# A change to a kernel

A Trainium2 kernel in Tile. Each change is traced through the code before it is run; then its result is given, and at the end why.

## The inputs

From the reference program:

~~~python
D_MODEL = 1024
BATCH = 1
SEQ = 1024
DEPTH = 1
MIX_WIDTH = D_MODEL
N_MIXERS = 4
GROUP_WIDTH = MIX_WIDTH // N_MIXERS
ATT_HEADS = 4
ATT_VDIM = GROUP_WIDTH // ATT_HEADS
ATT_QK = ATT_VDIM // 2
Q_BLOCK = 128
CONV_WIDTH = 31
CONV_GROUPS = 4
FNET_GROUPS = 4
SGU_CHUNK = 128
SGU_GROUPS = 4
D_FF = 4 * D_MODEL
EPS = 1e-6
A_COLS = 3 * GROUP_WIDTH
B_COLS = 2 * GROUP_WIDTH
C_COLS = GROUP_WIDTH
D_COLS = 2 * GROUP_WIDTH
IN_COLS = A_COLS + B_COLS + C_COLS + D_COLS
kernel_name = "hybrid_parallel_mixer_encoder"
_first_inputs = setup_inputs
_narrow_inputs = setup_inputs
~~~

The reference program's inputs, by name, type and shape:

~~~text
x: float32 [1, 1024, 1024]
norm1_g: float32 [1, 1024]
w_in: float32 [1, 1024, 2048]
lam_q1: float32 [1, 32]
lam_k1: float32 [1, 32]
lam_q2: float32 [1, 32]
lam_k2: float32 [1, 32]
subln_g: float32 [1, 64]
conv_dw_w: float32 [1, 31, 256]
conv_dw_b: float32 [1, 256]
conv_ln_g: float32 [1, 256]
conv_ln_b: float32 [1, 256]
conv_pw_w: float32 [1, 256, 256]
conv_pw_b: float32 [1, 256]
fnet_w: float32 [1, 4, 64, 64]
fnet_b: float32 [1, 256]
sgu_ln_g: float32 [1, 256]
sgu_ln_b: float32 [1, 256]
sgu_w: float32 [1, 4, 128, 128]
sgu_b: float32 [1, 4, 128]
w_out: float32 [1, 1024, 1024]
norm2_g: float32 [1, 1024]
w_up: float32 [1, 1024, 4096]
w_down: float32 [1, 4096, 1024]
final_g: float32 [1024]
~~~

## The kernel

This version passes the check below.

~~~python
import math
from contextlib import ExitStack
import numpy as np
import concourse.bass as bass
import concourse.tile as tile
from concourse import mybir
from concourse.masks import make_identity
F32 = mybir.dt.float32
F32R = mybir.dt.float32r
BF16 = mybir.dt.bfloat16
AF = mybir.ActivationFunctionType
ALU = mybir.AluOpType
AX = mybir.AxisListType
PSUM = bass.MemoryType.PSUM
DRAM = bass.MemoryType.DRAM
P = 128
S = 1024
D = 1024
NB = 8
HEADS = 4
TAPS = 31
PAD = 15
DFF = 4096
EPS = 1e-6
SCALE = 32 ** -0.5
LAM_INIT = 0.8 - 0.6 * math.exp(-0.3 * 0)
HALF = math.sqrt(0.5)
NVEC = 77
class Trunk:
    def __init__(self, ctx, tc, io):
        self.tc, self.nc, self.io = tc, tc.nc, io
        self.sb = ctx.enter_context(tc.tile_pool(name="sb", bufs=1))
        self.ps = ctx.enter_context(tc.tile_pool(name="ps", bufs=1, space=PSUM))
        self.dr = ctx.enter_context(tc.tile_pool(name="dr", bufs=1, space=DRAM))
        self.n = 0
        self.turn = 0
        self.wturn = 0
        self.shared = False
        self.pinned = False
        self.ticks = 0
        self.side = {}
        self.fillers = []
    def t(self, tag, shape, dt=F32, bufs=1):
        self.n += 1
        return self.sb.tile(shape, dt, tag=tag, name=f"{tag}_{self.n}", bufs=bufs)
    def big(self):
        self.n += 1
        return self.ps.tile([P, 1024], F32, tag="big", name=f"big_{self.n}", bufs=2)
    def sm(self, tag="tr"):
        self.n += 1
        return self.ps.tile([P, 512], F32, tag=tag, name=f"{tag}_{self.n}", bufs=2 if tag == "tr" else 1)
    def bank(self, tags):
        self.turn += 1
        return self.sm(tags[self.turn % len(tags)])
    def small(self, w, bufs=8):
        return self.t(f"c{w}", [P, w], F32, bufs=bufs)
    def at(self, tick, *fns):
        self.side.setdefault(tick, []).extend(fns)
    def tick(self):
        for f in self.side.pop(self.ticks, []):
            f()
        self.ticks += 1
    def fill(self, n=1):
        for _ in range(n):
            if self.fillers:
                self.fillers.pop(0)()
    def mm(self, *a, **k):
        self.tc.keep_in_program_order(self.nc.tensor.matmul(*a, **k))
    def tr(self, out, in_):
        self.tc.keep_in_program_order(self.nc.tensor.transpose(out, in_, self.ident))
    def split(self, src, hi, lo, eng=None):
        self.pin(self.nc.scalar.copy(hi, src))
        self.pin((eng or self.nc.vector).tensor_tensor(lo, src, hi.bitcast(F32), op=ALU.subtract))
    def pin(self, inst):
        if self.pinned:
            self.tc.keep_in_program_order(inst)
    def mm3(self, out, lh, ll, rh, rl, start, stop):
        self.mm(out, lh, rh, start=start, stop=False)
        self.mm(out, lh, rl, start=False, stop=False)
        self.mm(out, ll, rh, start=False, stop=stop)
    def power(self, out, in_, w):
        self.pin(self.nc.gpsimd.tensor_tensor(out, in_, self.mhalf[:, :w], op=ALU.pow))
    def rstd_of(self, ss, n, w=1):
        v = self.small(w)
        self.pin(self.nc.vector.tensor_scalar(v, ss, 1.0 / n, EPS, op0=ALU.mult, op1=ALU.add))
        r = self.small(w)
        self.power(r, v, w)
        return r
    def biased(self, src, b, hi, lo):
        self.nc.scalar.activation(hi, src, AF.Identity, bias=b)
        self.nc.vector.scalar_tensor_tensor(lo, src, b, hi.bitcast(F32), op0=ALU.add, op1=ALU.subtract)
    def wslots(self):
        if not self.shared:
            self.wturn ^= 1
        return [f"W{4 * self.wturn + x}" for x in range(4)]
    def weights(self, dram, j):
        slots = self.wslots()
        w, todo = [], []
        for h in range(2):
            hi = self.t(slots[h], [P, 4, 256], F32R)
            lo = self.t(slots[2 + h], [P, 4, 256], F32R)
            st = self.t("stg", [P, 4, 256], F32, bufs=3)
            self.pin(self.nc.sync.dma_start(st, dram[j, :, 4 * h:4 * h + 4, :]))
            todo.append(lambda eng=self.nc.gpsimd, st=st, hi=hi, lo=lo: self.split(st, hi, lo, eng))
            w += [(hi[:, k, :], lo[:, k, :]) for k in range(4)]
        return w, todo
    def constants(self):
        nc, io = self.nc, self.io
        self.ident = self.t("ident", [P, P])
        make_identity(nc, self.ident)
        self.mhalf = self.t("mhalf", [P, 32])
        nc.vector.memset(self.mhalf, -0.5)
        self.vec = self.t("vec", [P, NVEC])
        nc.sync.dma_start(self.vec, io["vec"])
        self.identb = self.t("identb", [P, P], BF16)
        nc.vector.tensor_copy(self.identb, self.ident)
        self.fold = self.t("fold", [P, 64])
        nc.vector.tensor_copy(self.fold[0:64], self.ident[0:64, 0:64])
        nc.vector.tensor_copy(self.fold[64:128], self.ident[64:128, 64:128])
        self.diag = self.t("diag", [P, HEADS, P], BF16)
        nc.gpsimd.dma_start(self.diag, io["diag"])
        v = self.vec
        self.dw_w = [v[:, 0:31], v[:, 31:62]]
        self.dw_b = [v[:, 62 + i:63 + i] for i in range(2)]
        self.ln_g = [v[:, 64 + i:65 + i] for i in range(2)]
        self.ln_b = [v[:, 66 + i:67 + i] for i in range(2)]
        self.pw_b = [v[:, 68 + i:69 + i] for i in range(2)]
        self.fn_b = [v[:, 70 + i:71 + i] for i in range(2)]
        self.subln = v[:, 72:73]
        self.sgu_b = [v[:, 73 + i:74 + i] for i in range(4)]
        self.qst = self.dr.tile([8, 112, S], F32, name="qst", tag="qst")
        self.kst = self.dr.tile([8, 112, S], F32, name="kst", tag="kst")
        self.vst = self.dr.tile([HEADS, P, NB, P], F32, name="vst", tag="vst")
    def bias_rows(self):
        keep = self.tc.keep_in_program_order
        for m in range(8):
            keep(self.nc.sync.dma_start(self.qst[m, 96:112, :], self.io["qbias"][m // 2]))
            keep(self.nc.sync.dma_start(self.kst[m, 96:112, :], self.io["kbias"]))
    def lam(self):
        nc, io = self.nc, self.io
        lv = self.t("lamv", [P, 4, 32])
        keep = self.tc.keep_in_program_order
        keep(nc.sync.dma_start(lv, io["lamv"].partition_broadcast(P)))
        keep(nc.vector.tensor_tensor(lv[:, 0:2, :], lv[:, 0:2, :], lv[:, 2:4, :], op=ALU.mult))
        d = self.small(2)
        nc.vector.tensor_reduce(d, lv[:, 0:2, :], axis=AX.X, op=ALU.add)
        e = self.small(2)
        nc.scalar.activation(e, d, AF.Exp)
        self.neglam = self.t("neglam", [P, 1])
        nc.vector.tensor_scalar(self.neglam, e[:, 1:2], -LAM_INIT, None, op0=ALU.add)
        nc.vector.tensor_tensor(self.neglam, self.neglam, e[:, 0:1], op=ALU.subtract)
    def norm(self, xt, xn, gain):
        nc = self.nc
        ss = self.small(1)
        self.pin(nc.scalar.activation(xn, xt, AF.Square, accum_out=ss))
        r = self.rstd_of(ss, D)
        self.pin(nc.vector.scalar_tensor_tensor(xn, xt, r, gain, op0=ALU.mult, op1=ALU.mult))
    def transposed(self, tags):
        return [[self.t(tags[2 * q + x], [P, 2, 512], F32R) for x in range(2)] for q in range(4)]
    def xb(self, x, k, tb):
        return self.xt[tb // 4][k // 2][x][:, k % 2, tb % 4 * P:tb % 4 * P + P]
    def transpose_in(self, xn, tb, qs, banks):
        pvs = [pt.rearrange("p (k t) -> p k t", k=2) for pt in banks]
        for q, pv in zip(qs, pvs):
            for i, x in enumerate(xn):
                for k in range(2):
                    c = 2 * q + k
                    self.tr(pv[:, k, i * P:(i + 1) * P], x[:, c * P:(c + 1) * P])
        ts = slice(tb % 4 * P, tb % 4 * P + 2 * P)
        for q, pv in zip(qs, pvs):
            hi, lo = self.xt[tb // 4][q]
            self.split(pv, hi[:, :, ts], lo[:, :, ts])
    def columns(self):
        w = self.ahead
        if self.groups:
            self.ahead, todo = self.weights(self.io["w_in"], self.groups.pop(0))
            for f in todo:
                f()
        return w
    def cols_transposed(self, w, j):
        out = self.big()
        cs = slice(j * P, j * P + P)
        for h in range(2):
            ts = slice(512 * h, 512 * h + 512)
            for k in range(8):
                hi, lo = self.xt[h][k // 2]
                self.mm3(out[:, ts], w[k][0][:, cs], w[k][1][:, cs], hi[:, k % 2, :], lo[:, k % 2, :], k == 0, k == 7)
                if k % 4 == 3:
                    self.tick()
        return out
    def cols_tokens(self, w, tb):
        out = self.sm()[:, 0:256]
        for k in range(8):
            self.mm3(out, self.xb(0, k, tb), self.xb(1, k, tb), w[k][0], w[k][1], k == 0, k == 7)
        return out
    def phase_x(self):
        nc, io = self.nc, self.io
        self.xt = [self.transposed([f"X{8 * h + x}" for x in range(8)]) for h in range(2)]
        xt = [self.t(f"T{tb}", [P, D]) for tb in range(NB)]
        xn = [self.t(f"T{8 + tb}", [P, D]) for tb in range(NB)]
        gain = self.t("gain", [P, D])
        self.pinned = True
        for tb in range(NB):
            self.pin(nc.sync.dma_start(xt[tb], io["x"][tb * P:(tb + 1) * P, :]))
            if tb == 1:
                self.pin(nc.sync.dma_start(gain, io["norm1_g"].partition_broadcast(P)))
                w, todo = self.weights(io["w_in"], self.groups.pop(0))
        for tb in (0, 1):
            self.norm(xt[tb], xn[tb], gain)
        todo[0]()
        for g in (0, 2, 4, 6):
            if g > 0:
                self.mixer_d_u(w, range(max(g - 3, 0), g - 1))
            pt = self.big()
            banks = [pt[:, :512], pt[:, 512:], self.sm("av"), self.sm("fl")]
            self.transpose_in(xn[g:g + 2], g, range(4), banks)
            if g == 0:
                todo[1](nc.vector)
            if g < 6:
                for tb in (g + 2, g + 3):
                    self.norm(xt[tb], xn[tb], gain)
        self.mixer_d_u(w, (5,))
        self.ahead = None
        self.columns()
        self.pinned = False
        self.mixer_d_u(w, (6, 7))
    def mixer_d_u(self, w, tbs):
        if self.ticks == 0:
            self.u = [self.t(f"T{17 + h}", [P, 4, 256]) for h in range(2)]
        for tb in tbs:
            pt = self.cols_tokens(w, tb)
            self.pin(self.nc.scalar.copy(self.u[tb // 4][:, tb % 4, :], pt))
            self.tick()
    def mixer_d_v(self):
        nc, io = self.nc, self.io
        gb = self.t("stg", [P, 2, 256], F32, bufs=3)
        nc.sync.dma_start(gb, io["sgu_gb"].partition_broadcast(P))
        w = self.columns()
        self.vh = [self.t(("T19", "T20")[h], [P, 4, 256], F32R) for h in range(2)]
        self.vl = [self.t(f"T{16 - 16 * h}", [P, 4, 256], F32R) for h in range(2)]
        dv = [self.t(f"T{7 + h}", [P, 4, 256]) for h in range(2)]
        for tb in range(NB):
            h, i = divmod(tb, 4)
            pt = self.cols_tokens(w, tb)
            nc.scalar.copy(dv[h][:, i, :], pt)
            if i == 0:
                mv = self.t("c8", [P, 2, 4], F32, bufs=8)
            st6 = self.small(6)
            nc.vector.bn_stats(st6, dv[h][:, i, :])
            nc.vector.bn_aggr(mv[:, :, i], st6)
            if i == 3:
                var = self.small(4)
                nc.vector.tensor_scalar(var, mv[:, 1, :], EPS, None, op0=ALU.add)
                r = self.small(4)
                self.power(r, var, 4)
                for x in range(4):
                    vt = dv[h][:, x, :]
                    nc.vector.tensor_scalar(vt, vt, mv[:, 0, x:x + 1], r[:, x:x + 1], op0=ALU.subtract, op1=ALU.mult)
                for x, op in enumerate((ALU.mult, ALU.add)):
                    nc.gpsimd.tensor_tensor(dv[h], dv[h], gb[:, x, :].unsqueeze(1).broadcast_to([P, 4, 256]), op=op)
                self.split(dv[h], self.vh[h], self.vl[h])
            self.tick()
    def mixer_d_load(self):
        nc, io = self.nc, self.io
        self.sguw = self.t("T15", [P, 2, 4, P], F32R)
        st = self.t("stg", [P, 4, P], F32, bufs=3)
        nc.sync.dma_start(st, io["sgu_wT"])
        self.split(st, self.sguw[:, 0], self.sguw[:, 1])
    def mixer_d_gate(self, g):
        nc = self.nc
        pt = self.bank(("av", "fl"))
        ps = pt.rearrange("p (n c) -> p n c", n=8)
        gs = slice(64 * g, 64 * g + 64)
        for h in range(2):
            self.mm3(ps[:, 4 * h:4 * h + 4, :], self.sguw[:, 0, g, :], self.sguw[:, 1, g, :],
                     self.vh[h][:, :, gs], self.vl[h][:, :, gs], True, True)
        for h in range(2):
            ug = self.u[h][:, :, gs]
            nc.vector.scalar_tensor_tensor(ug, ps[:, 4 * h:4 * h + 4, :], self.sgu_b[g], ug, op0=ALU.add, op1=ALU.mult)
    def mixer_d_out(self, c, h):
        if c == h == 0:
            tags = ["T7", "T8", "T5", "T6"]
            self.yd = [[self.t(tags[2 * i + x], [P, S], F32R) for x in range(2)] for i in range(2)]
        pt = self.bank(("av", "fl"))
        for i in range(4):
            self.tr(pt[:, i * P:(i + 1) * P], self.u[h][:, i, c * P:(c + 1) * P])
        ts = slice(512 * h, 512 * h + 512)
        self.split(pt, self.yd[c][0][:, ts], self.yd[c][1][:, ts])
    def mixer_b_cols(self):
        nc = self.nc
        w = self.columns()
        sig = [self.t(f"T{13 + c}", [P, S]) for c in range(2)]
        for c in range(2):
            g = self.cols_transposed(w, c)
            nc.scalar.activation(sig[c], g, AF.Sigmoid)
        w = self.columns()
        self.z, self.acc = [], []
        for c in range(2):
            z = self.t(f"T{1 + c}", [P, S + 2 * PAD])
            nc.gpsimd.memset(z[:, 0:PAD], 0.0)
            nc.gpsimd.memset(z[:, PAD + S:], 0.0)
            a = self.cols_transposed(w, c)
            nc.vector.tensor_tensor(z[:, PAD:PAD + S], a, sig[c], op=ALU.mult)
            self.z.append(z)
    def conv_tap(self, c, j):
        nc, z = self.nc, self.z[c]
        if j == 0:
            self.acc.append(self.t(f"T{3 + c}", [P, S]))
            nc.vector.tensor_scalar(self.acc[c], z[:, 0:S], self.dw_w[c][:, 0:1], self.dw_b[c], op0=ALU.mult, op1=ALU.add)
        else:
            nc.vector.scalar_tensor_tensor(self.acc[c], z[:, j:j + S], self.dw_w[c][:, j:j + 1], self.acc[c],
                                           op0=ALU.mult, op1=ALU.add)
    def mixer_b_load(self):
        nc, io = self.nc, self.io
        self.pw = self.t("T1", [P, 2, 2, 256], F32R)
        st = self.t("stg", [P, 2, 256], F32, bufs=3)
        nc.sync.dma_start(st, io["conv_pw_w"])
        self.split(st, self.pw[:, 0], self.pw[:, 1])
    def mixer_b_norm(self, q):
        nc = self.nc
        if q == 0:
            self.xc = [self.t(("T0", "T16")[h], [P, 4, 256]) for h in range(2)]
            self.sq = self.t("T2", [P, 2, 2, 256])
        pt = self.sm("av")
        for i in range(2):
            for c in range(2):
                tb = 2 * q + i
                self.tr(pt[:, (2 * i + c) * P:(2 * i + c + 1) * P], self.acc[c][:, tb * P:(tb + 1) * P])
        pv = pt.rearrange("p (n c) -> p n c", c=64)
        mu = self.small(8)
        nc.vector.tensor_reduce(mu, pv, axis=AX.X, op=ALU.add)
        nc.vector.tensor_scalar(mu, mu, 1.0 / 64, None, op0=ALU.mult)
        x = self.xc[q // 2][:, 2 * (q % 2):2 * (q % 2) + 2, :].rearrange("p i (g c) -> p (i g) c", c=64)
        nc.vector.tensor_tensor(x, pv, mu.unsqueeze(2).broadcast_to([P, 8, 64]), op=ALU.subtract)
        s2 = self.sq[:, q % 2].rearrange("p i (g c) -> p (i g) c", c=64)
        nc.scalar.activation(s2, x, AF.Square)
        var = self.small(8)
        nc.vector.tensor_reduce(var, s2, axis=AX.X, op=ALU.add)
        rs = self.rstd_of(var, 64, 8)
        nc.vector.tensor_tensor(x, x, rs.unsqueeze(2).broadcast_to([P, 8, 64]), op=ALU.mult)
    def mixer_b_silu(self, c, h):
        nc = self.nc
        if c == h == 0:
            self.zh = [self.t(f"T{12 + i}", [P, S], F32R) for i in range(2)]
            self.zl = [self.t(f"T{3 + i}", [P, S], F32R) for i in range(2)]
        pt = self.bank(("av", "fl"))
        for i in range(4):
            self.tr(pt[:, i * P:(i + 1) * P], self.xc[h][:, i, c * P:(c + 1) * P])
        z2 = self.sq.rearrange("p a b c -> p (a b c)")[:, 512 * (c % 2):512 * (c % 2) + 512]
        nc.scalar.activation(z2, pt, AF.Silu, bias=self.ln_b[c], scale=self.ln_g[c])
        ts = slice(512 * h, 512 * h + 512)
        self.split(z2, self.zh[c][:, ts], self.zl[c][:, ts])
    def mixer_b_out(self, c, h):
        if c == h == 0:
            tags = ["T17", "T18", "T9", "T10"]
            self.yb = [[self.t(tags[2 * i + x], [P, S], F32R) for x in range(2)] for i in range(2)]
        pt = self.sm("fl")
        ts = slice(512 * h, 512 * h + 512)
        cs = slice(c * P, c * P + P)
        for k in range(2):
            self.mm3(pt, self.pw[:, 0, k, cs], self.pw[:, 1, k, cs], self.zh[k][:, ts], self.zl[k][:, ts], k == 0, k == 1)
        self.biased(pt, self.pw_b[c], self.yb[c][0][:, ts], self.yb[c][1][:, ts])
    def qk_cols(self, which):
        nc = self.nc
        w = self.columns()
        dst = (self.qst, self.kst)[which]
        for j in range(2):
            ps = self.cols_transposed(w, j)
            hi = self.t("stg", [P, S], F32R, bufs=3)
            lo = self.t("stg", [P, S], F32R, bufs=3)
            if which == 0:
                nc.scalar.activation(hi, ps, AF.Copy, scale=SCALE)
                nc.vector.scalar_tensor_tensor(lo, ps, SCALE, hi.bitcast(F32), op0=ALU.mult, op1=ALU.subtract)
                rows = (hi, hi, lo)
            else:
                self.split(ps, hi, lo)
                rows = (hi, lo, hi)
            for m in range(4):
                for r in range(3):
                    nc.sync.dma_start(dst[4 * j + m, 32 * r:32 * r + 32, :], rows[r][32 * m:32 * m + 32, :].bitcast(F32))
    def v_cols(self):
        nc = self.nc
        w = self.columns()
        for tb in range(NB):
            pt = self.cols_tokens(w, tb)
            vv = self.t("avs", [P, HEADS, P], F32R, bufs=2)
            src = pt.rearrange("p (h c) -> p h c", h=HEADS)
            self.split(src, vv[:, :, 0:64], vv[:, :, 64:128])
            nc.sync.dma_start(self.vst[:, :, tb, :].rearrange("h p x -> p h x"), vv.bitcast(F32))
            self.tick()
    def mixer_c_cols(self):
        w = self.columns()
        tags = ["T9", "T10", "T11", "T12"]
        self.ct = [[self.t(tags[2 * c + x], [P, S], F32R) for x in range(2)] for c in range(2)]
        for c in range(2):
            ps = self.cols_transposed(w, c)
            self.split(ps, self.ct[c][0], self.ct[c][1])
    def mixer_c_load(self):
        nc, io = self.nc, self.io
        self.fc = self.t("T14", [P, 2, P], F32R)
        nc.gpsimd.dma_start(self.fc, io["dft_ch"])
        self.nyq = self.t("nyq", [P, 2], F32R)
        nc.gpsimd.dma_start(self.nyq, io["nyq"])
    def mixer_c_channels(self, q):
        if q == 0:
            self.x1 = [self.t(("T13", "T0")[h], [P, 4, 256]) for h in range(2)]
        pt = self.sm("fl")
        for i in range(2):
            ts = slice((2 * q + i) * P, (2 * q + i + 1) * P)
            for c in range(2):
                self.mm3(pt[:, 256 * i + c * P:256 * i + (c + 1) * P], self.ct[c][0][:, ts], self.ct[c][1][:, ts],
                         self.fc[:, 0, :], self.fc[:, 1, :], True, True)
        self.nc.scalar.copy(self.x1[q // 2][:, 2 * (q % 2):2 * (q % 2) + 2, :], pt.rearrange("p (i c) -> p i c", i=2))
    def mixer_c_eight(self):
        nc, io = self.nc, self.io
        tt, stt = nc.vector.tensor_tensor, nc.vector.scalar_tensor_tensor
        x1 = self.x1
        sa = self.t("T9", [P, 4, 256])
        da = self.t("T10", [P, 4, 256])
        tt(sa, x1[0], x1[1], op=ALU.add)
        tt(da, x1[0], x1[1], op=ALU.subtract)
        em = self.t("T14", [P, 4, 256])
        c0 = self.t("T17", [P, 4, 256])
        c1 = self.t("T18", [P, 4, 256])
        tt(em[:, 0:2, :], sa[:, 0:2, :], sa[:, 2:4, :], op=ALU.add)
        tt(c0[:, 2:4, :], sa[:, 0:2, :], sa[:, 2:4, :], op=ALU.subtract)
        tt(c0[:, 0, :], em[:, 0, :], em[:, 1, :], op=ALU.add)
        tt(c0[:, 1, :], em[:, 0, :], em[:, 1, :], op=ALU.subtract)
        self.csh = [self.t(x, [P, 4, 256], F32R) for x in ("T11", "T12")]
        self.csl = [self.t(x, [P, 4, 256], F32R) for x in ("T13", "T0")]
        self.split(c0, self.csh[0], self.csl[0])
        tt(em[:, 2, :], da[:, 1, :], da[:, 3, :], op=ALU.subtract)
        tt(em[:, 3, :], da[:, 1, :], da[:, 3, :], op=ALU.add)
        stt(c1[:, 0, :], em[:, 2, :], HALF, da[:, 0, :], op0=ALU.mult, op1=ALU.add)
        stt(c1[:, 1, :], em[:, 2, :], -HALF, da[:, 0, :], op0=ALU.mult, op1=ALU.add)
        stt(c1[:, 2, :], em[:, 3, :], HALF, da[:, 2, :], op0=ALU.mult, op1=ALU.add)
        stt(c1[:, 3, :], em[:, 3, :], HALF, da[:, 2, :], op0=ALU.mult, op1=ALU.subtract)
        self.split(c1, self.csh[1], self.csl[1])
        self.tabs = []
        for i, tag in enumerate(("T15", "T16", "T19", "T20")):
            tb = self.t(tag, [P, 2, 8, 64], F32R)
            nc.gpsimd.dma_start(tb, io["dft_pos"][i])
            self.tabs.append(tb)
        fw = self.fw = self.t("T14", [P, 2, 2, 256], F32R)
        self.fwn = self.t("gain", [P, 2, 256], F32R)
        raw = self.t("stg", [P, 4, 256], F32, bufs=3)
        nc.sync.dma_start(raw[0:66], io["fnet_w4"])
        tt(raw[0:66, 0, :], raw[0:66, 0, :], raw[0:66, 1, :], op=ALU.add)
        tt(raw[0:62, 2, :], raw[0:62, 3, :], raw[0:62, 2, :], op=ALU.subtract)
        self.split(raw[0:66, 0, :], fw[0:66, 0, 0, :], fw[0:66, 0, 1, :])
        self.split(raw[0:62, 2, :], fw[0:62, 1, 0, :], fw[0:62, 1, 1, :])
        for x in range(2):
            nc.vector.tensor_scalar(self.fwn[0:62, x, :], fw[0:62, 1, x, :].bitcast(F32), -1.0, None, op0=ALU.mult)
        self.ah = self.t("T17", [66, 2, 514], F32R)
        self.al = self.t("T18", [66, 2, 514], F32R)
        self.bh = self.t("T9", [62, 2, 514], F32R)
        self.bl = self.t("T10", [62, 2, 514], F32R)
        for b in (self.bh, self.bl):
            nc.vector.memset(b.bitcast(F32)[:, :, 512:514], 0.0)
    def mixer_c_positions(self, pr, which):
        cosr = {0: (0, 0), 4: (0, 1), 2: (0, 2), 1: (1, 0), 3: (1, 1)}
        sinr = {2: (0, 3), 1: (1, 2), 3: (1, 3)}
        n0, n = ((0, 66), (66, 62))[which]
        cs = slice(pr * P + n0, pr * P + n0 + n)
        pv = self.sm("fl").rearrange("p (r k) -> p r k", r=8)[0:n]
        tc, ts = self.tabs[2 * which], self.tabs[2 * which + 1]
        def stat(ref):
            i, j = ref
            return self.csh[i][:, j, cs], self.csl[i][:, j, cs]
        for r in (0, 4):
            self.mm3(pv[:, r, :], *stat(cosr[r]), tc[:, 0, r, :], tc[:, 1, r, :], True, True)
        for r in (2, 1, 3):
            rr = slice(r, 9 - r, 8 - 2 * r)
            self.mm3(pv[:, rr, :], *stat(cosr[r]), tc[:, 0, rr, :], tc[:, 1, rr, :], True, False)
            self.mm3(pv[:, rr, :], *stat(sinr[r]), ts[:, 0, rr, :], ts[:, 1, rr, :], False, True)
        hi, lo = ((self.ah, self.al), (self.bh, self.bl))[which]
        self.split(pv.rearrange("p r k -> p k r"), hi[:, pr, 0:512].rearrange("p (k r) -> p k r", r=8),
                   lo[:, pr, 0:512].rearrange("p (k r) -> p k r", r=8))
        if which == 0:
            pn = self.sm("av")[0:n, 0:2]
            lh, ll = stat(cosr[0])
            self.mm(pn, lh, self.nyq, start=True, stop=False)
            self.mm(pn, ll, self.nyq, start=False, stop=True)
            self.split(pn, hi[:, pr, 512:514], lo[:, pr, 512:514])
    def mixer_c_out(self, pr, half):
        if pr == half == 0:
            tags = ["T15", "T11", "T19", "T20"]
            self.yc = [[self.t(tags[2 * c + x], [P, S], F32R) for x in range(2)] for c in range(2)]
        fw = self.fw
        ws = slice(pr * P, pr * P + P)
        ks = slice(half, half + 512)
        pt = self.sm("fl")
        self.mm3(pt, fw[0:66, 0, 0, ws], fw[0:66, 0, 1, ws], self.ah[:, pr, ks], self.al[:, pr, ks], True, False)
        m = fw[:, 1] if half == 0 else self.fwn
        self.mm3(pt, m[0:62, 0, ws], m[0:62, 1, ws], self.bh[:, pr, ks], self.bl[:, pr, ks], False, True)
        os = slice(0, 512) if half == 0 else slice(1023, 511, -1)
        self.biased(pt, self.fn_b[pr], self.yc[pr][0][:, os], self.yc[pr][1][:, os])
    def load_k(self, h, tags):
        self.ks[h] = []
        for m in range(2):
            kt = self.t(tags[m], [112, S], F32R, bufs=3 if tags[m] == "stg" else 1)
            self.nc.sync.dma_start(kt.bitcast(F32), self.kst[2 * h + m])
            self.ks[h].append(kt)
    def load_v(self, h):
        v = self.t(f"X{4 + h % 2}", [P, NB, P], F32R)
        self.nc.sync.dma_start(v.bitcast(F32), self.vst[h])
        self.vs[h] = v
    def load_q(self, h, half, tag):
        self.qt[h] = self.t(tag, [112, 2, 512], F32R, bufs=3 if tag == "stg" else 1)
        self.nc.sync.dma_start(self.qt[h].bitcast(F32), self.qst[2 * h:2 * h + 2, :, 512 * half:512 * half + 512].rearrange("m r t -> r m t"))
    def scores(self, n, step):
        nc = self.nc
        h, pr = 2 * (n // 8) + n % 2, n % 8 // 2
        i, m = divmod(step, 2)
        if step == 0:
            if n == 0:
                self.load_k(0, ("stg", "stg"))
                self.load_q(0, 0, "stg")
            else:
                if n == 2 or pr == 0:
                    self.load_k(h, (f"X{2 * (h % 2)}", f"X{2 * (h % 2) + 1}"))
                if n == 2 or pr % 2 == 0:
                    self.load_q(h, pr // 2, f"X{6 + h % 2}")
                if pr == 0:
                    self.load_v(h)
            self.st[n] = dict(h=h, pr=pr, sums=[None, None], rec=[None, None], w=[[None, None], [None, None]])
        st = self.st[n]
        qb = 2 * pr + i
        if m == 0:
            st["sums"][i] = self.small(2)
        sc = self.big()
        q = self.qt[h][:, m, (qb % 4) * P:(qb % 4 + 1) * P]
        for kh in range(2):
            own = qb - 4 * kh
            if not 0 <= own < 4:
                parts = [(0, 4)]
            else:
                parts = [x for x in ((0, own), (own, own + 1), (own + 1, 4)) if x[0] < x[1]]
            for x, y in parts:
                cs = slice(512 * kh + P * x, 512 * kh + P * y)
                dg = x == own and y == own + 1
                self.mm(sc[:, cs], q, self.ks[h][m][:, cs], start=True, stop=not dg)
                if dg:
                    self.mm(sc[:, cs], self.identb, self.diag[:, h, :], start=False, stop=True)
        nm = self.small(1)
        nc.vector.tensor_reduce(nm, sc, axis=AX.X, op=ALU.max, negate=True)
        if m == 0:
            tag = self.p1.pop(0)
            self.p1.append(tag)
        else:
            tag = f"W{4 + qb % 4}"
        p = self.t(tag, [P, S])
        nc.scalar.activation(p, sc, AF.Exp, bias=nm, accum_out=st["sums"][i][:, m:m + 1])
        st["w"][i][m] = p
        if m == 1:
            self.combine(n, i)
    def combine(self, n, i):
        nc = self.nc
        st = self.st[n]
        sums = st["sums"][i]
        rec = st["rec"][i] = self.small(2)
        nc.vector.reciprocal(rec, sums)
        cc = self.small(1)
        nc.vector.scalar_tensor_tensor(cc, sums[:, 0:1], self.neglam, rec[:, 1:2], op0=ALU.mult, op1=ALU.mult)
        p1, p2 = st["w"][i]
        if i == 1:
            nc.vector.scalar_tensor_tensor(p1, p2, cc, p1, op0=ALU.mult, op1=ALU.add)
        else:
            nc.gpsimd.tensor_scalar(p2, p2, cc, 0.0, op0=ALU.mult, op1=ALU.add)
            nc.gpsimd.tensor_tensor(p1, p1, p2, op=ALU.add)
    def turned(self, n, kp):
        st = self.st[n]
        pv = self.sm().rearrange("p (k q) -> p k q", k=2)
        for i in range(2):
            for kk in range(2):
                kb = 2 * kp + kk
                self.tr(pv[:, kk, i * P:(i + 1) * P], st["w"][i][0][:, kb * P:(kb + 1) * P])
        wt = self.t(("X12", "X13")[kp % 2], [P, 2, 2, 256], F32R)
        self.split(pv, wt[:, 0], wt[:, 1])
        st["wt"] = st.get("wt", []) + [wt]
    def apply(self, n, kp):
        st = self.st[n]
        if kp == 0:
            st["av"] = self.sm("av")
        av, v, wt = st["av"], self.vs[st["h"]], st["wt"][kp]
        for kk in range(2):
            kb = 2 * kp + kk
            if kb > 0:
                self.mm(av[0:64, 0:256], v[:, kb, 0:64], wt[:, 1, kk, :], start=False, stop=False)
            self.mm(av[:, 0:256], v[:, kb, :], wt[:, 0, kk, :], start=kb == 0, stop=kb == 7)
            if kb == 0:
                self.mm(av[0:64, 0:256], v[:, kb, 0:64], wt[:, 1, kk, :], start=False, stop=False)
        if kp == 3:
            st["avs"] = self.t("avs", [P, 256], F32, bufs=2)
            self.nc.scalar.copy(st["avs"], av[:, 0:256])
    def heads_out(self, n):
        nc = self.nc
        st = self.st[n]
        po = self.sm("fl")
        for i in range(2):
            self.mm(po[:, 64 * i:64 * i + 64], st["avs"][:, i * P:(i + 1) * P], self.fold, start=True, stop=True)
        ss = self.small(2)
        oo = self.t("oo", [P, P], F32, bufs=2)
        nc.scalar.copy(oo, po[:, 0:P])
        junk = self.t("junk", [P, P], F32)
        for i in range(2):
            nc.scalar.activation(junk[:, 64 * i:64 * i + 64], oo[:, 64 * i:64 * i + 64], AF.Square,
                                 scale=st["rec"][i][:, 0:1], accum_out=ss[:, i:i + 1])
        st["oo"], st["r"] = oo, self.rstd_of(ss, 64, 2)
    def heads_scaled(self, n):
        st = self.st.pop(n)
        h, pr = st["h"], st["pr"]
        for i in range(2):
            qb = 2 * pr + i
            self.nc.vector.tensor_scalar(self.ya[qb // 4][:, qb % 4, 64 * h:64 * h + 64], st["oo"][:, 64 * i:64 * i + 64],
                                         st["rec"][i][:, 0:1], st["r"][:, i:i + 1], op0=ALU.mult, op1=ALU.mult)
    def attention(self):
        N = 4 * HEADS
        ahead = 6
        a = {pr: self.w_out_a(pr) for pr in range(4)}
        for n in range(N):
            for kp in range(4):
                self.turned(n, kp)
                if kp > 0:
                    self.apply(n, kp - 1)
                m, step = divmod(4 * n + kp + ahead, 4)
                if m < N:
                    self.scores(m, step)
                if n > 0:
                    if kp == 1:
                        self.heads_out(n - 1)
                    if kp == 3:
                        self.heads_scaled(n - 1)
                self.fill()
            self.apply(n, 3)
            if n == 0:
                self.fillers += self.w_out_bcd()
            if n in (10, 12, 14):
                self.fillers += a[(n - 10) // 2]
        self.tail = a[3]
    def attended(self, pr):
        nc, ya = self.nc, self.ya
        pv = self.sm("fl").rearrange("p (c q) -> p c q", c=2)
        for c in range(2):
            for i in range(2):
                qb = 2 * pr + i
                self.tr(pv[:, c, i * P:(i + 1) * P], ya[qb // 4][:, qb % 4, c * P:(c + 1) * P])
        yt = self.yt = self.t("stg", [P, 2, 2, 256], F32R, bufs=3)
        nc.scalar.activation(yt[:, 0], pv, AF.Copy, scale=self.subln_s)
        nc.vector.scalar_tensor_tensor(yt[:, 1], pv, self.subln_s, yt[:, 0].bitcast(F32), op0=ALU.mult, op1=ALU.subtract)
    def w_out_bcd(self):
        nc, io = self.nc, self.io
        tags = ["T0", "T1", "T2", "T3", "T4", "T12", "T13", "T16"]
        self.x2 = [None] * NB
        ys = self.yb + self.yc + self.yd
        box = {}
        def load(j):
            slots = self.wslots()
            box["w"] = []
            for h in range(2):
                hi = self.t(slots[h], [P, 3, 256], F32R)
                lo = self.t(slots[2 + h], [P, 3, 256], F32R)
                st = self.t("stg", [P, 3, 256], F32, bufs=3)
                nc.sync.dma_start(st, io["w_out"][j, :, 2 + 3 * h:5 + 3 * h, :])
                self.split(st, hi, lo, nc.gpsimd)
                box["w"] += [(hi[:, k, :], lo[:, k, :]) for k in range(3)]
        def part(j, tb):
            ts = slice(tb * P, tb * P + P)
            if j == 0:
                self.x2[tb] = self.t(tags[tb], [P, D])
                nc.sync.dma_start(self.x2[tb], io["x"][tb * P:(tb + 1) * P, :])
            pt, w = self.sm("fl"), box["w"]
            for k in range(6):
                self.mm3(pt[:, :256], ys[k][0][:, ts], ys[k][1][:, ts], w[k][0], w[k][1], k == 0, k == 5)
            xs = self.x2[tb][:, 256 * j:256 * j + 256]
            nc.vector.tensor_tensor(xs, pt[:, :256], xs, op=ALU.add)
        pieces = []
        for j in range(4):
            pieces += [lambda j=j: load(j)] + [lambda j=j, tb=tb: part(j, tb) for tb in range(NB)]
        return pieces + [self.w_out_a_weights]
    def w_out_a_weights(self):
        nc, io = self.nc, self.io
        slots = self.wslots()
        self.wa = []
        for k in range(2):
            hi = self.t(slots[k], [P, D], F32R)
            lo = self.t(slots[2 + k], [P, D], F32R)
            st = self.t("stg", [P, D], F32, bufs=3)
            nc.sync.dma_start(st.rearrange("p (j c) -> p j c", j=4), io["w_out"][:, :, k, :].rearrange("j p c -> p j c"))
            self.split(st, hi, lo, nc.gpsimd)
            self.wa.append((hi, lo))
        self.p1.remove("gain")
        self.gain = self.t("gain", [P, D])
        nc.sync.dma_start(self.gain, io["norm2_g"].partition_broadcast(P))
    def w_out_a(self, pr):
        nc = self.nc
        xn = []
        def rows(i, j):
            yt, wa = self.yt, self.wa
            tb = 2 * pr + i
            ts = slice(i * P, i * P + P)
            pt = self.sm("fl")
            cs = slice(512 * j, 512 * j + 512)
            for k in range(2):
                self.mm3(pt, yt[:, 0, k, ts], yt[:, 1, k, ts], wa[k][0][:, cs], wa[k][1][:, cs], k == 0, k == 1)
            nc.vector.tensor_tensor(self.x2[tb][:, cs], pt, self.x2[tb][:, cs], op=ALU.add)
            if j == 1:
                xn.append(self.t("stg", [P, D], F32, bufs=3))
                self.norm(self.x2[tb], xn[i], self.gain)
        def turn(q):
            if pr % 2 == 0 and q == 0:
                tags = (("T5", "T6", "T7", "T8", "T9", "T10", "T11", "T15"),
                        ("T17", "T18", "T19", "T20", "X0", "X1", "X4", "X6"))[pr // 2]
                self.xt[pr // 2] = self.transposed(tags)
            self.transpose_in(xn, 2 * pr, [q], [self.sm("fl") if pr < 3 else self.bank(("tr", "fl", "tr", "av"))])
        return [lambda: self.attended(pr)] + [lambda i=i, j=j: rows(i, j) for i in range(2) for j in range(2)] + [
            lambda q=q: turn(q) for q in range(4)]
    def up_weights(self, f):
        i = f % 2
        tags = ("X2", "X3") if f == 2 else (f"W{4 + 2 * i}", f"W{5 + 2 * i}")
        wu = [self.t(tag, [P, 8, P], F32R) for tag in tags]
        st = self.t("stg", [P, 8, P], F32, bufs=3)
        self.nc.sync.dma_start(st, self.io["w_up"][f])
        self.split(st, wu[0], wu[1])
        self.wu[f] = wu
    def down_weights(self, f):
        i = f % 2
        wd = [self.t(f"W{2 * i + x}", [P, D], F32R) for x in range(2)]
        st = self.t("stg", [P, D], F32, bufs=3)
        self.nc.sync.dma_start(st, self.io["w_down"][f])
        self.split(st, wd[0], wd[1])
        self.wd[f] = wd
    def up(self, f, h):
        nc = self.nc
        if h == 0:
            if f == 2:
                self.ups[f] = [self.sm(), self.sm()]
            else:
                up = self.big()
                self.ups[f] = [up[:, 0:512], up[:, 512:1024], up]
        up, wu = self.ups[f], self.wu[f]
        for k in range(8):
            hi, lo = self.xt[h][k // 2]
            self.mm3(up[h], wu[0][:, k, :], wu[1][:, k, :], hi[:, k % 2, :], lo[:, k % 2, :], k == 0, k == 7)
        if h == 1:
            r = self.t(("X13", "X14")[f % 2], [P, S])
            if f == 2:
                for i in range(2):
                    nc.scalar.activation(r[:, 512 * i:512 * i + 512], up[i], AF.Relu)
            else:
                nc.scalar.activation(r, up[2], AF.Relu)
            nc.vector.tensor_tensor(r, r, r, op=ALU.mult)
            gh = self.t(f"X{7 + f % 3}", [P, S], F32R)
            gl = self.t(f"X{10 + f % 3}", [P, S], F32R)
            self.split(r, gh, gl)
            self.gs[f] = gh, gl
    def down(self, f, tb):
        ts = slice(tb * P, tb * P + P)
        for j in range(2):
            cs = slice(512 * j, 512 * j + 512)
            pt = self.bank(("tr", "av", "tr", "fl"))
            for i in range(2):
                g, d = self.gs[f + i], self.wd[f + i]
                self.mm3(pt, g[0][:, ts], g[1][:, ts], d[0][:, cs], d[1][:, cs], i == 0, i == 1)
            self.nc.vector.tensor_tensor(self.x2[tb][:, cs], pt, self.x2[tb][:, cs], op=ALU.add)
    def mlp(self):
        self.wu, self.wd, self.ups, self.gs = {}, {}, {}, {}
        last = DFF // P - 2
        for f in range(3):
            self.up_weights(f)
        self.heads_out(15)
        self.fill(len(self.fillers))
        self.up(0, 0)
        self.heads_scaled(15)
        self.fillers += self.tail
        self.fill(1)
        self.up(1, 0)
        self.fill(4)
        self.up(2, 0)
        self.fill(4)
        self.up(0, 1)
        self.up(1, 1)
        for f in range(0, last + 2, 2):
            for i in range(2):
                self.down_weights(f + i)
                if f < last and f + i > 0:
                    self.up_weights(f + 2 + i)
            if f == 0:
                self.up(2, 1)
            elif f < last:
                self.up(f + 2, 0)
            for tb in range(NB):
                self.down(f, tb)
                if f == last:
                    self.final(tb)
            if f < last:
                if f > 0:
                    self.up(f + 2, 1)
                self.up(f + 3, 0)
                self.up(f + 3, 1)
    def final(self, tb):
        nc, io = self.nc, self.io
        if tb == 0:
            self.gain = self.t("gain", [P, D])
            nc.sync.dma_start(self.gain, io["final_g"].partition_broadcast(P))
        o = self.t(("X2", "X3")[tb % 2], [P, D])
        self.norm(self.x2[tb], o, self.gain)
        nc.sync.dma_start(io["out"][tb * P:(tb + 1) * P, :], o)
    def run(self):
        self.constants()
        self.groups = [6, 4, 3, 7, 5, 0, 1, 2]
        for x in range(2 * TAPS):
            self.at(20 + 2 * x // 3, lambda x=x: self.conv_tap(x // TAPS, x % TAPS))
        self.at(26, self.mixer_d_load, self.mixer_c_load, self.bias_rows, self.lam)
        for g in range(4):
            self.at(39 + g, lambda g=g: self.mixer_d_gate(g))
        for x in range(4):
            self.at(43 + x, lambda x=x: self.mixer_d_out(x // 2, x % 2))
        for q in range(4):
            self.at(43 + q, lambda q=q: self.mixer_c_channels(q))
        self.at(46, self.mixer_c_eight)
        for x in range(4):
            self.at(52 + 2 * x, lambda x=x: self.mixer_c_positions(x // 2, x % 2))
        self.at(55, self.mixer_b_load)
        for x in range(4):
            self.at(60 + x, lambda x=x: self.mixer_c_out(x // 2, x % 2))
        for x in range(2):
            self.at(62 + x, lambda x=x: self.scores(0, x))
        self.phase_x()
        self.mixer_b_cols()
        self.mixer_d_v()
        self.mixer_c_cols()
        self.qk_cols(0)
        self.qk_cols(1)
        self.st, self.vs, self.ks, self.qt = {}, {}, {}, {}
        self.p1 = ["T14", "gain", "X8", "X9", "X10", "X11"]
        self.subln_s = self.t("sublns", [P, 1])
        self.nc.vector.tensor_scalar(self.subln_s, self.subln, 1.0 - LAM_INIT, None, op0=ALU.mult)
        self.v_cols()
        assert not self.side
        self.shared, self.wturn = True, 0
        for q in range(4):
            self.mixer_b_norm(q)
        self.load_v(0)
        self.ya = [self.t(("X14", "X15")[i], [P, 4, 256]) for i in range(2)]
        for x in range(4):
            self.scores(*divmod(2 + x, 4))
            self.mixer_b_silu(x // 2, x % 2)
        self.fillers += [lambda x=x: self.mixer_b_out(x // 2, x % 2) for x in range(4)]
        self.attention()
        self.shared = False
        self.mlp()
def _f32r(a):
    b = np.ascontiguousarray(a, np.float32).view(np.uint32).astype(np.uint64)
    b = (b + 0x7FF + ((b >> 12) & 1)) & 0xFFFFF000
    return b.astype(np.uint32).view(np.float32)
def _pair(a):
    hi = _f32r(a.astype(np.float32))
    lo = _f32r((a - hi.astype(np.float64)).astype(np.float32))
    return hi, lo
def _constants():
    c = {}
    ch = np.arange(64)[:, None]
    cos = np.cos(2 * np.pi * ch * np.arange(33) / 64)
    sin = np.sin(2 * np.pi * ch * np.arange(1, 32) / 64)
    m = np.zeros((128, 128))
    for g in range(2):
        m[64 * g:64 * g + 64, 33 * g:33 * g + 33] = cos
        m[64 * g:64 * g + 64, 66 + 31 * g:97 + 31 * g] = sin
    c["dft_ch"] = np.stack(_pair(m), 1)
    b = np.arange(128)[:, None, None]
    r = np.arange(8)[None, :, None]
    k = 8 * np.arange(64)[None, None, :] + r
    ang = 2 * np.pi * ((b * k) % 1024) / 1024
    sg = np.where(r > 4, 1.0, -1.0)
    tabs = [np.cos(ang), sg * np.sin(ang), np.sin(ang), -sg * np.cos(ang)]
    c["dft_pos"] = np.stack([np.stack(_pair(t / 256), 1) for t in tabs])
    c["nyq"] = np.repeat(((-1.0) ** np.arange(128) / 256)[:, None], 2, 1).astype(np.float32)
    slopes = [2.0 ** (-8.0 * (i + 1) / HEADS) for i in range(HEADS)]
    pos = np.arange(S)
    ind = (pos[None, :] // P == np.arange(NB)[:, None]).astype(np.float64)
    sign = np.sign(pos[None, :] // P - np.arange(NB)[:, None])
    c["kbias"] = np.concatenate([ind, ind * pos], 0).astype(np.float32)
    c["qbias"] = np.stack([np.concatenate([-s * sign * pos, s * sign], 0) for s in slopes]).astype(np.float32)
    d = np.abs(np.arange(P)[:, None] - np.arange(P)[None, :])
    c["diag"] = np.stack([-s * d for s in slopes], 1).astype(np.float32)
    return c
def _layouts(a):
    o = {}
    f = lambda n: np.asarray(a[n])
    o["x"] = f("x")[0]
    for n in ("norm1_g", "norm2_g"):
        o[n] = f(n)[0]
    o["final_g"] = f("final_g")
    for n in ("w_in", "w_out"):
        w = f(n)[0]
        o[n] = w.reshape(8, P, w.shape[1] // 256, 256).transpose(2, 1, 0, 3)
    o["w_up"] = f("w_up")[0].reshape(8, P, DFF // P, P).transpose(2, 1, 0, 3)
    o["w_down"] = f("w_down")[0].reshape(DFF // P, P, D)
    o["lamv"] = np.stack([f(n)[0] for n in ("lam_q1", "lam_q2", "lam_k1", "lam_k2")])
    o["sgu_gb"] = np.stack([f("sgu_ln_g")[0], f("sgu_ln_b")[0]])
    o["sgu_wT"] = f("sgu_w")[0].transpose(2, 0, 1)
    o["conv_pw_w"] = f("conv_pw_w")[0].reshape(2, P, 256).transpose(1, 0, 2)
    two = lambda n: f(n)[0].reshape(2, P).T
    dw = f("conv_dw_w")[0].reshape(TAPS, 2, P).transpose(2, 1, 0).reshape(P, 2 * TAPS)
    sub = np.tile(f("subln_g")[0], 2)[:, None]
    o["vec"] = np.concatenate([dw, two("conv_dw_b"), two("conv_ln_g"), two("conv_ln_b"), two("conv_pw_b"),
                               two("fnet_b"), sub, f("sgu_b")[0].T], 1)
    w = f("fnet_w")[0]
    w4 = np.zeros((66, 4, 2, 128), w.dtype)
    for pr in range(2):
        for g in range(2):
            e = slice(64 * g, 64 * g + 64)
            wg = w[2 * pr + g]
            w4[33 * g:33 * g + 33, 0, pr, e] = wg[0:33]
            w4[33 * g + 1:33 * g + 32, 1, pr, e] = wg[63:32:-1]
            w4[31 * g:31 * g + 31, 2, pr, e] = wg[1:32]
            w4[31 * g:31 * g + 31, 3, pr, e] = wg[63:32:-1]
    o["fnet_w4"] = w4.reshape(66, 4, 256)
    return {n: np.ascontiguousarray(v) for n, v in o.items()}
def kernel(**inputs):
    import concourse.bacc as bacc
    from concourse.bass_utils import run_bass_kernel_spmd
    nc = bacc.Bacc("TRN2", target_bir_lowering=False, num_devices=1)
    arrays, io = {}, {}
    for name, a in {**_layouts(inputs), **_constants()}.items():
        a = np.ascontiguousarray(a)
        arrays[f"in_{name}_dram"] = a
        io[name] = nc.dram_tensor(f"in_{name}_dram", a.shape, mybir.dt.from_np(a.dtype), kind="ExternalInput").ap()
    io["out"] = nc.dram_tensor("out_0_dram", (S, D), F32, kind="ExternalOutput").ap()
    with tile.TileContext(nc, schedule_with_timeline_sim=True) as tc, ExitStack() as ctx:
        Trunk(ctx, tc, io).run()
    r = run_bass_kernel_spmd(nc, [arrays], core_ids=[0])
    return r.results[0]["out_0_dram"].reshape(1, S, D)
~~~

## The check

Each version is built for the chip and then run in the instruction-level simulator with its race detector on. The run must end, and the outputs must be finite and agree with the reference within bounds. A version can fail by a data race, a semaphore race, a deadlock, NaN or inf, wrong values, a read of memory that it has not written, or a refusal by the build. The simulator fills memory that was never written with NaN and refuses most reads of bytes that still belong to an earlier tile. Tile gives a tile its slot at its first write; tiles of one tag take their slots in the order in which the code first writes them, while other ready work may be reordered; a deadlock over slots is found when the kernel is built.

## Change 1, to the kernel above

~~~diff
--- before.py
+++ after.py
@@ -633,8 +633,6 @@
                         self.heads_scaled(n - 1)
                 self.fill()
             self.apply(n, 3)
-            if n == 0:
-                self.fillers += self.w_out_bcd()
             if n in (10, 12, 14):
                 self.fillers += a[(n - 10) // 2]
         self.tail = a[3]
@@ -820,10 +818,14 @@
             self.at(43 + q, lambda q=q: self.mixer_c_channels(q))
         self.at(46, self.mixer_c_eight)
         for x in range(4):
-            self.at(52 + 2 * x, lambda x=x: self.mixer_c_positions(x // 2, x % 2))
-        self.at(55, self.mixer_b_load)
+            self.at(52 + x, lambda x=x: self.mixer_c_positions(x // 2, x % 2))
+        self.at(50, self.mixer_b_load)
         for x in range(4):
-            self.at(60 + x, lambda x=x: self.mixer_c_out(x // 2, x % 2))
+            self.at(56 + x, lambda x=x: self.mixer_c_out(x // 2, x % 2))
+        for q in range(4):
+            self.at(56 + q, lambda q=q: self.mixer_b_norm(q))
+        for x in range(4):
+            self.at(60 + x, lambda x=x: self.mixer_b_silu(x % 2, x // 2))
         for x in range(2):
             self.at(62 + x, lambda x=x: self.scores(0, x))
         self.phase_x()
@@ -839,14 +841,12 @@
         self.v_cols()
         assert not self.side
         self.shared, self.wturn = True, 0
-        for q in range(4):
-            self.mixer_b_norm(q)
         self.load_v(0)
         self.ya = [self.t(("X14", "X15")[i], [P, 4, 256]) for i in range(2)]
         for x in range(4):
             self.scores(*divmod(2 + x, 4))
-            self.mixer_b_silu(x // 2, x % 2)
-        self.fillers += [lambda x=x: self.mixer_b_out(x // 2, x % 2) for x in range(4)]
+            self.mixer_b_out(x // 2, x % 2)
+        self.fillers += self.w_out_bcd()
         self.attention()
         self.shared = False
         self.mlp()
~~~

### Trace

1. The diff, hunk by hunk.
   - `attention`: the append of `w_out_bcd()` after n == 0 goes. It touches the `fillers` order, W slots, `stg`, and tags T0–T4, T12, T13 and T16.
   - `run`, positions: from ticks 52, 54, 56, 58 to 52–55. It touches PSUM `fl` and `av`, the tables in T15, T16, T19, T20, and `csh`/`csl`.
   - `mixer_b_load`: from tick 55 to 50, tag T1 and one `stg`.
   - `mixer_c_out`: from ticks 60–63 to 56–59, `yc` in T15, T11, T19, T20.
   - `mixer_b_norm`: from after `v_cols` to ticks 56–59. It touches `av`, T0, T16, T2, `c8`, and reads `acc`.
   - `mixer_b_silu`: to ticks 60–63 with arguments `(x % 2, x // 2)`, tags T12, T13, T3, T4.
   - Tail: `mixer_b_out` beside the four scores, then `fillers += w_out_bcd()`.

2. Tick numbering. `phase_x` ticks 8 times (0–7). `mixer_b_cols` makes four `cols_transposed` calls of 4 ticks (8–23), `mixer_d_v` 8 (24–31), `mixer_c_cols` 8 (32–39), `qk_cols(0)` 40–47, `qk_cols(1)` 48–55, `v_cols` 56–63. Everything scheduled is at 63 or below, so `assert not self.side` holds.

3. Filler order. `w_out_bcd` has 4·9+1 = 37 pieces, now popped from the first `fill()`. At four per n, piece 37 is popped at n = 9, kp = 0. `a[0]` is appended after n = 10, by which time `self.wa` exists. `ys` needs `yb`, `yc` and `yd`; `yb` is created in `mixer_b_out(0,0)` in the tail loop before `w_out_bcd()` is called. This part closes.

4. Positions at 52–55. `mixer_c_eight` runs at tick 46 and produces `tabs`, `csh`, `csl` and `ah` to `bl` before 52. The last reader of the tables and of `csl` is x = 3 at tick 55. `mixer_c_out` at 56 reads `ah`, `al`, `bh`, `bl`, all written by 55, and puts `yc` into T15, T11, T19, T20, whose old tiles have no reader after 55. Closed by the tick numbers.

5. `mixer_b_load` at 50 takes T1, the slot of `z[0]`. Taps run at `20 + 2 * x // 3`; c = 0 is x = 0..30, the last at 20 + 20 = 40. `z[0]` has no reader after tick 40. Closed.

6. Taps for c = 1 are x = 31..61. x = 31 falls at 40. Near the end: x = 56 at 57, x = 57 and 58 at 58, x = 59 at 59, x = 60 and 61 at 60. The diff does not alter this line. Is `acc[1]` complete when `mixer_b_norm(0)` runs at 56? That function does `self.tr(..., self.acc[c][:, tb * P:(tb + 1) * P])` for c = 0 and 1. At tick 56 the latest tap is x = 55 (20 + 110//3 = 56), so six taps of c = 1 are missing. At q = 3, tick 59, x = 60 and 61 are still missing. Dependencies follow program order: the later taps become write-after-read successors of the transposes. Channels 128–255 of mixer B would therefore be normalised from a partial convolution, a fault in values if the kernel runs.

7. Tag T2. `mixer_b_norm(0)` does `self.sq = self.t("T2", [P, 2, 2, 256])`, while `z[1]` is `T{1 + c}` = T2 with bufs = 1. Does `z[1]` still have readers? The taps at 57–60 read `z[:, j:j + S]`, j = 25..30. The first write of `sq` is `nc.scalar.activation(s2, x, AF.Square)` of q = 0. It needs the slot, so it needs the release of `z[1]`, which follows every accessor, x = 61 included. On its own this only delays `sq`; whether it closes a loop depends on what those taps need.

8. What the late taps need. Tap x = 59 (tick 59) writes all of `acc[1]`. `mixer_b_norm(2)` at tick 58 precedes it in the code and transposes `acc[1]`, so tap 59 waits for those transposes. They write `pt = self.sm("av")`, and `av` has one buffer. The previous `av` tile is that of `mixer_b_norm(1)` at 57; no other function at ticks 57–58 takes `av` (`mixer_c_out` uses `fl`, `cols_tokens` uses `tr`). Its release needs both readers: the reduce into `mu` and the subtract into `x` of q = 1.

9. What `mu` of q = 1 needs. `mu = self.small(8)` is tag `c8`. In q = 0 the `c8` first writes are `mu`, `var`, then `v` and `r` in `rstd_of(var, 64, 8)`. Eight slots would have room, but first writes of one tag keep code order, so `mu` of q = 1 comes after `var` of q = 0. That `var` is `nc.vector.tensor_reduce(var, s2, ...)`, which reads `sq`.

10. The loop: `sq` write of q = 0 → release of `z[1]` → tap 59 → transposes of norm(2) → release of the `av` tile of norm(1) → `mu` of q = 1 → `var` of q = 0 → `sq` write of q = 0. Could reordering open it? Each edge is a data dependency, a slot with one buffer, or the tag's first-write order, and none depends on timing. In the earlier order all norms came after `v_cols`, so `z[1]` had no later reader.

11. Silu. `(x % 2, x // 2)` gives (0,0), (1,0), (0,1), (1,1); the first creates `zh` and `zl`. T3 and T4 are `acc`, last read by norm(3) at 59 and last written by x = 61 at tick 60, ahead of silu in that tick's list. T12 and T13 held `csh[1]` and `csl[0]`, last read at 55. No separate fault.

12. The tail. `mixer_b_out` reads `pw`, `zh`, `zl`, all filled by tick 63. Its tags T17, T18, T9, T10 held `ah`, `al`, `bh`, `bl`, last read at 59. Scores at 62 put a tile in T14, where `fw` was last read at 59. These close.

13. Weighing. Two faults share one cause: norms at 56–59 stand before the last taps at 57–60. The slot loop in step 10 stands on every schedule and is met at build, before any value exists. The partial convolution in step 6 would give finite wrong values, but only if the loop were somehow avoided. The forecast is a deadlock over slots found by the build, with wrong values as the next possibility.

Verdict before the run: it deadlocks (chance of passing: 2 in 100).

### Result

The version deadlocked.

~~~text
DeadlockException: Deadlock detected!
Tile X6_372_2445 (needed by I-2446, InstDMACopy from kernel.py::510) is waiting for a slot of tag 'X6' of pool 'sb' (bufs=1); all of that tag's slots are held by X6_13_88.
Tile X7_333_2301 (needed by I-2302, InstDMACopy from kernel.py::510) is waiting for a slot of tag 'X7' of pool 'sb' (bufs=1); all of that tag's slots are held by X7_14_89.
Tile T1_377_2458 (needed by I-2459, InstDMACopy from kernel.py::669) is waiting for a slot of tag 'T1' of pool 'sb' (bufs=1); all of that tag's slots are held by T1_232_1602.
Tile X0_370_2441 (needed by I-2442, InstDMACopy from kernel.py::502) is waiting for a slot of tag 'X0' of pool 'sb' (bufs=1); all of that tag's slots are held by X0_7_82.
Tile X1_371_2443 (needed by I-2444, InstDMACopy from kernel.py::502) is waiting for a slot of tag 'X1' of pool 'sb' (bufs=1); all of that tag's slots are held by X1_8_83.
Tile X2_331_2297 (needed by I-2298, InstDMACopy from kernel.py::502) is waiting for a slot of tag 'X2' of pool 'sb' (bufs=1); all of that tag's slots are held by X2_9_84.
Tile X3_332_2299 (needed by I-2300, InstDMACopy from kernel.py::502) is waiting for a slot of tag 'X3' of pool 'sb' (bufs=1); all of that tag's slots are held by X3_10_85.
Tile stg_354_2369 (needed by I-2370, InstDMACopy from kernel.py::662) is waiting for a slot of tag 'stg' of pool 'sb' (bufs=3); all of that tag's slots are held by stg_298_2177, stg_299_2179, stg_300_2181.
Tile T0_366_2407 (needed by I-2408, InstDMACopy from kernel.py::669) is waiting for a slot of tag 'T0' of pool 'sb' (bufs=1); all of that tag's slots are held by T0_253_1871.
Tile T2_255_1873 (needed by I-1883, InstActivation from kernel.py::336) is waiting for a slot of tag 'T2' of pool 'sb' (bufs=1); all of that tag's slots are held by T2_116_701.
Tile av_272_1987 (needed by I-1988, InstMatmult from kernel.py::70) is waiting for a slot of tag 'av' of pool 'ps' (bufs=1); all of that tag's slots are held by av_264_1930.
[cut]
~~~

## Trying a fix

Step 10 found this loop: `T2_255_1873` is `sq`, wanted by the Square activation I-1883, and `T2_116_701` is `z[1]`; `av_272_1987` against `av_264_1930` is its `av` edge. Every tap must precede `mixer_b_norm(0)` at tick 56, which cures step 6's partial sums too.

~~~diff
--- before.py
+++ after.py
@@ -809,5 +809,5 @@
         self.groups = [6, 4, 3, 7, 5, 0, 1, 2]
         for x in range(2 * TAPS):
-            self.at(20 + 2 * x // 3, lambda x=x: self.conv_tap(x // TAPS, x % TAPS))
+            self.at(20 + 4 * x // 7, lambda x=x: self.conv_tap(x // TAPS, x % TAPS))
         self.at(26, self.mixer_d_load, self.mixer_c_load, self.bias_rows, self.lam)
         for g in range(4):
~~~

The last tap, x = 61, moves to 20 + 244 // 7 = 54, so `z[1]` and `acc[1]` are finished before tick 56. The first tap of c = 1, x = 31, moves to 37, well after `z[1]` is made by tick 24, and T4 is free. No tile is added. The remaining risk is a hidden fault in the moved silu or the earlier fillers; removing `gain` from `p1` at n = 9 only waits for that n's transposes. A pass is likely. Chance of passing: 91 in 100.

The patched version passed the check.

The run confirms that with the last tap on tick 54 the build finishes and the values agree; the patched version was not run on a chip. The `c8` edge was not tested alone. The patch cures the fault and keeps the whole change. It gives up the spread of the taps over ticks 55 to 60. Norms placed after the last tap at tick 60 would also order it, but would take back part of that move.

## Why change 1 failed

A consumer that stands in the code before the last pieces of its producer must not take a single slot that those pieces still read, if those pieces also wait for work that needs the slot; if they do not, the take only delays the consumer. Here Tile releases `z[1]` only after all its accessors, and tap 59 among them waits, as a write after a read, for the transposes of norm(2). Those wait through the single `av` buffer and the code order of the first writes in `c8` for the write of `sq`. Before the change, the norms came after `v_cols`, so the unchanged tap line was harmless.

On a chip. The build stops while the instructions are being ordered, so no program exists and nothing reaches a chip.

The trace in hindsight. One detail is false: step 11 says that `acc` is last read by norm(3) at 59, but taps x = 60 and 61 at tick 60 also read `acc[1]` as they update it. They stand ahead of silu in that tick's list, so the step's conclusion holds.

Steps 7 to 10 decided it, and they hold. Counting `self.n` from the tile `T2_255_1873` gives `av` 264 for q = 1 and `av` 272 for q = 2, as in the message.

The `c8` edge of step 9 rests on the first-write rule and is not confirmed by a printed line. Step 6's partial convolution is real in the code but was never run. The patched version does not have it. Steps 4, 5, 11 and 12 cover moves that the patched version keeps, and it passed.

To carry over. When a consumer is moved earlier in a tick schedule, compute the tick of the producer's last piece. Check that the data is complete. Where a single-slot tag that the consumer takes is still held for the producer's later pieces, check also that those pieces do not wait for work behind that take.
